# A change to a kernel

A Trainium2 kernel in Tile. Each change is traced through the code before it is run; then its result is given, and at the end why.

## The inputs

From the reference program:

~~~python
D_MODEL = 2048
BATCH = 1
SEQ = 256
DEPTH = 1
GRID_W = 64
WIN_R = 8
WIN_C = 16
ATTN_HEADS = 8
HEAD_DIM = 128
D_ATTN = ATTN_HEADS * HEAD_DIM
D_CONV = D_MODEL // 2
CONV_WIDTH = 31
CONV_PAD = CONV_WIDTH // 2
D_FF = -(-8 * D_MODEL // (3 * 256)) * 256
EPS = 1e-6
IN_SPLITS = [D_ATTN, D_ATTN, D_ATTN, D_CONV, D_CONV, D_MODEL, D_MODEL]
N_IN = sum(IN_SPLITS)
DEPTH_2 = 2
SB_HEADS = 8
SB_HEAD_DIM = 128
SB_WIDTH = SB_HEADS * SB_HEAD_DIM
POOL_WINDOWS = (2, 4, 8, 16)
POOL_GROUPS = len(POOL_WINDOWS)
POOL_WIDTH = D_MODEL - SB_WIDTH
POOL_GROUP_DIM = POOL_WIDTH // POOL_GROUPS
MIX_WIDTH = SB_WIDTH + POOL_WIDTH
EVEN_IN = 4 * SB_WIDTH + 2 * POOL_WIDTH
BLOCK_Q = 128
RWKV_HEAD_DIM = 64
RWKV_HEADS = D_MODEL // RWKV_HEAD_DIM
DECAY_LORA = 96
ICLR_LORA = 96
GN_EPS = 64e-5
L2_EPS = 1e-12
LN_EPS = 1e-5
DEEPNORM_ALPHA = (2 * DEPTH_2) ** 0.25
DEEPNORM_BETA = (8 * DEPTH_2) ** -0.25
N_EVEN = (DEPTH_2 + 1) // 2
N_ODD = DEPTH_2 // 2
_drawn_inputs = setup_inputs
def setup_inputs(seed=0):
    out = dict(first_inputs(seed))
    for name, value in second_inputs(seed + 1).items():
        if name != "x":
            out[name + "_2"] = value
    return out
def setup_inputs(seed=0):
    import zlib
    import numpy as np
    out = dict(_drawn_inputs(seed))
    spreads = {}
    factors = {'conv_ln_b': 3.09,
     'od_w1_2': 8.0,
     'od_w2_2': 8.0,
     'od_a0_2': 7.508,
     'od_k_k_2': 30.801,
     'od_k_a_2': 5.575,
     'od_gn_w_2': 6.726,
     'od_gn_b_2': 25.154}
    for name, (base, spread) in spreads.items():
        noise = np.random.default_rng([zlib.crc32(name.encode()), seed]).standard_normal(out[name].shape)
        drawn = base * np.exp(spread * noise) if base else spread * noise
        out[name] = __import__('jax').numpy.asarray(drawn.astype(out[name].dtype))
    for name, factor in factors.items():
        out[name] = (out[name] * factor).astype(out[name].dtype)
    return out
~~~

## The kernel

This version passes the check below. Parts that the changes do not touch are left out, as marked.

~~~python
import math
from collections import deque
from contextlib import ExitStack
import concourse.bass as bass
import concourse.tile as tile
from concourse import mybir
F32 = mybir.dt.float32
F32R = mybir.dt.float32r
AF = mybir.ActivationFunctionType
ALU = mybir.AluOpType
AX = mybir.AxisListType
P = 128
# ... lines 13 to 29 left out
class Mega:
    def __init__(self, ctx, tc, a, out):
        self.ctx, self.tc, self.nc, self.a, self.out = ctx, tc, tc.nc, a, out
        self.bg, self.loads, self.ready = [], deque(), deque()
        self.cp = ctx.enter_context(tc.tile_pool(name="const", bufs=1))
# ... lines 35 to 64 left out
    def ahead(self, make, first, wait, n=KT, fetch=None):
        X = [make(k) for k in range(first)]
        items = [lambda: None] * (2 * wait) + self.fetching(lambda k: X.append(make(k)), first, n, fetch)
        self.spread(items, len(items) / 2)
        return X
    def fetching(self, make, first, n, fetch):
        def go(k):
            def run():
                for i in range(k if k == first else k + 2, min(k + 3, n)):
                    if fetch:
                        fetch(i)
                if k >= first:
                    make(k)
            return run
        return [go(k) for k in range(first, n)]
# ... lines 80 to 115 left out
    def ws(self, W, col0, X, evac):
# ... lines 117 to 119 left out
        for k0 in range(0, kt, 2):
            wh, wl = self.next_w(W, col0, k0)
            for n in range(4):
                c = slice(n * P, n * P + P)
                o = ps[n][:, :T]
                for kk in range(2):
                    k = k0 + kk
                    x = X[k]
                    nc.tensor.matmul(o, wh[:, kk, c], x[:, 0], start=k == 0, stop=False)
                    nc.tensor.matmul(o, wh[:, kk, c], x[:, 1], start=False, stop=False)
                    nc.tensor.matmul(o, wl[:, kk, c], x[:, 0], start=False, stop=k == kt - 1)
# ... lines 131 to 133 left out
    def ts(self, W, col0, X, evac, tiles=None):
# ... lines 135 to 137 left out
        for k0 in range(k1, k2, 2):
            wh, wl = self.next_w(W, col0, k0)
            for t in range(2):
                c = slice(t * P, t * P + P)
                for kk in range(2):
                    k = k0 + kk
                    x = X[k - k1]
                    nc.tensor.matmul(ps[t], x[:, 0, c], wh[:, kk], start=k == k1, stop=False)
                    nc.tensor.matmul(ps[t], x[:, 0, c], wl[:, kk], start=False, stop=False)
                    nc.tensor.matmul(ps[t], x[:, 1, c], wh[:, kk], start=False, stop=k == k2 - 1)
# ... lines 148 to 204 left out
        st = self.sp1.tile([P, nblk, P], F32, name="vst")
# ... lines 206 to 509 left out
    def even(self, X):
# ... lines 511 to 520 left out
        last = {}
# ... lines 522 to 534 left out
        for c in range(2):
            def ev_v(t, ps, c=c):
                last["v"] = nc.scalar.activation(out=v[:, t, c * 512:c * 512 + 512], in_=ps, func=AF.Copy)
# ... lines 538 to 540 left out
        def head(h):
# ... lines 542 to 557 left out
            def s2():
# ... lines 559 to 568 left out
                last["exp"] = nc.scalar.activation(out=z, in_=z, func=AF.Exp)
# ... lines 570 to 600 left out
        with self.tc.issue_after(last["v"].ins):
# ... lines 602 to 614 left out
        for g2 in range(2):
            wh, wl = self.next_w("ev_w_pool_2", 0, 4 * g2)
            for g in range(2):
                for n in range(2):
                    ps = self.acc()[:, :T]
                    c = slice(n * P, n * P + P)
                    for kk in range(2):
                        x = pooled[4 * g2 + 2 * g + kk]
                        wi = 2 * g + kk
                        nc.tensor.matmul(ps, wh[:, wi, c], x[:, 0], start=kk == 0, stop=False)
                        nc.tensor.matmul(ps, wh[:, wi, c], x[:, 1], start=False, stop=False)
                        nc.tensor.matmul(ps, wl[:, wi, c], x[:, 0], start=False, stop=kk == 1)
# ... lines 627 to 629 left out
        with self.tc.issue_after(last["exp"].ins):
# ... lines 631 to 666 left out
    def odd(self, stats):
# ... lines 668 to 738 left out
        def lora(i, w1, w2, func, evac):
# ... lines 740 to 762 left out
            def first(k):
# ... lines 764 to 787 left out
            for k in range(KT):
                out += [first(k)] + ([prep(k + 2)] if k + 2 < KT else [])
# ... lines 790 to 819 left out
        kctx = ExitStack()
        kp = kctx.enter_context(self.tc.tile_pool(name="proj", bufs=1))
        def w4(name):
            return kp.tile([P, 4, 4, CH + 1], F32, tag="w4", name=name, bufs=9)
        def t4(name):
            return w4(name).rearrange("p a b c -> p (a b c)")[:, :1024]
        v64 = lambda t: t.rearrange("p (n s) -> p n s", s=CH)
        v44 = lambda t: t.rearrange("p (n c s) -> p n c s", n=4, c=4)
        def store(j, role, t, src):
            for cp in range(2):
                nc.sync.dma_start(out=spill[j][:, cp, role, t], in_=v44(src)[:, :, 2 * cp:2 * cp + 2, :])
        def k_post(j, kr, kk, first):
            st = {}
            csg = cs[j // 2][:, 4 * (j % 2):4 * (j % 2) + 4]
            ag = aa[j // 2][:, 4 * (j % 2):4 * (j % 2) + 4].rearrange("p n t -> p (n t)")
            def norm():
                st["rn"] = sq = t4("sq")
                nc.scalar.activation(out=sq, in_=kk, func=AF.Square)
                rs = self.sp.tile([P, 16], F32, tag="rs", name="rs", bufs=2)
                self.head_sums(rs, sq)
                nc.vector.tensor_scalar(out=rs, in0=rs, scalar1=1e-24, scalar2=None, op0=ALU.max)
                nc.gpsimd.tensor_tensor(out=rs, in0=rs, in1=self.mhalf, op=ALU.pow)
                st["rs"] = rs
            def spread_norm():
                rb = t4("rb")
                nc.scalar.activation(out=v64(rb), in_=st["rs"].unsqueeze(2).broadcast_to((P, 16, CH)), func=AF.Copy)
                for q in range(2):
                    ps = self.aux()
                    for n in range(2):
                        for t in range(2):
                            c = t * 512 + (2 * q + n) * P
                            nc.tensor.transpose(ps[:, n * T + t * P:n * T + t * P + P], rb[:, c:c + P], self.ident)
                    c = slice(q * 512, q * 512 + 512)
                    nc.vector.tensor_tensor(out=kk[:, c], in0=ps, in1=kk[:, c], op=ALU.mult)
            def decays():
                st["e"], st["ei"] = e65, ei = w4("e65"), t4("ei")
                nc.scalar.activation(out=e65, in_=csg, func=AF.Exp, scale=-DECAY)
                nc.scalar.activation(out=v44(ei), in_=csg[:, :, :, 1:], func=AF.Exp, scale=DECAY)
                nc.gpsimd.tensor_copy(pc[:, 4 * j:4 * j + 4, :], e65[:, :, :, CH])
                st["r"] = rr = t4("rl")
                dma(out=rr, in_=rd[j])
            def row_a():
                e16 = st["e"].rearrange("p n c s -> p (n c) s")
                st["at"] = at = st["rn"]
                nc.vector.scalar_tensor_tensor(out=v64(at), in0=v64(kk), scalar=-1.0, in1=e16[:, :, 0:CH],
                                               op0=ALU.mult, op1=ALU.mult)
            def row_r():
                e16 = st["e"].rearrange("p n c s -> p (n c) s")
                nc.gpsimd.tensor_tensor(out=v64(st["r"]), in0=v64(st["r"]), in1=e16[:, :, 1:], op=ALU.mult)
            def row_b():
                nc.vector.tensor_tensor(out=kk, in0=kk, in1=ag, op=ALU.mult)
                nc.vector.tensor_tensor(out=kk, in0=kk, in1=st["ei"], op=ALU.mult)
            def row_k1():
                for n in range(4):
                    c = slice(n * T, n * T + T)
                    nc.gpsimd.tensor_scalar(out=ag[:, c], in0=ag[:, c], scalar1=-1.0,
                                            scalar2=self.v1("k_a", 4 * j + n), op0=ALU.add, op1=ALU.mult)
            def row_k2():
                nc.vector.scalar_tensor_tensor(out=kr, in0=ag, scalar=1.0, in1=kr, op0=ALU.add, op1=ALU.mult)
                nc.vector.tensor_tensor(out=kr, in0=kr, in1=st["ei"], op=ALU.mult)
            def blocks(cp):
                def go():
                    ps = self.aux().rearrange("p (u s) -> p u s", u=8)
                    for h2, hs in enumerate(HALF):
                        for u in range(8):
                            i = u % 4 * 4 + 2 * cp + u // 4
                            nc.tensor.matmul(ps[hs, u], v64(kk)[hs, i], v64(st["at"])[hs, i], start=True, stop=True)
                    st["mt", cp] = mt = kp.tile([P, 8, CH], F32, tag="mt", name="mt", bufs=2)
                    nc.vector.tensor_tensor(out=mt, in0=ps, in1=gmask[:, 0, 0:CH].unsqueeze(1).broadcast_to((P, 8, CH)),
                                            op=ALU.mult)
                return go
            def store_m(cp):
                def go():
                    for h2 in range(2):
                        for b in range(2):
                            o = h2 * 64 + b * 32
                            nc.sync.dma_start(
                                out=md[j // 2][j % 2, h2, b, cp * 8:cp * 8 + 8].rearrange("u s t -> s u t"),
                                in_=st["mt", cp][o:o + 32, :, b * 32:b * 32 + 32])
                return go
# ... lines 900 to 908 stand in the diff
            def ev_k(n, ps, i, kr=kr, kk=kk):
                c = slice(n * T, n * T + T)
                nc.scalar.activation(out=kr[:, c], in_=ps, func=AF.Copy)
                nc.scalar.activation(out=kk[:, c], in_=ps, func=AF.Copy, scale=self.v1("k_k", i + n))
            if j == 3:
                Xv = mix(3)
            self.ws("od_w_k_2", 512 * j, Xk, lambda n, ps, j=j: ev_k(n, ps, 4 * j))
            if q:
                self.flush(q)
            items, late = k_post(j, kr, kk, late)
            q = self.spread(items + (late if j == 3 else []), 7 if j < 3 else 12)
        vall = self.h
        inverted, wait = set(), [lambda: None]
        def inverse(s):
            st = {}
            def load():
                st["t"] = t = pp.tile([P, 3, 32, 32], F32, tag="xg", name="inv32")
                nc.sync.dma_start(out=t[:, 0], in_=md[s].rearrange("g h b u s t -> (g h b u) s t"))
                nc.gpsimd.memset(t[:, 1], 0.0)
                diag = t[:, 1].rearrange("p s t -> p (s t)")[:, 0:1024:33]
                nc.gpsimd.memset(diag, 1.0)
            def column(i):
                def go():
                    m, x, w = (st["t"][:, n] for n in range(3))
                    n = 31 - i
                    w = w.rearrange("p s t -> p (s t)")[:, :n * (i + 1)].rearrange("p (s j) -> p s j", s=n)
                    nc.vector.tensor_tensor(out=w, in0=m[:, i, i + 1:].unsqueeze(2).broadcast_to((P, n, i + 1)),
                                            in1=x[:, i:i + 1, 0:i + 1].broadcast_to((P, n, i + 1)), op=ALU.mult)
                    nc.vector.tensor_tensor(out=x[:, i + 1:, 0:i + 1], in0=x[:, i + 1:, 0:i + 1], in1=w, op=ALU.add)
                return go
            def store():
                inverted.add(s)
                nc.sync.dma_start(out=xd32[s].rearrange("g h b u s t -> (g h b u) s t"), in_=st["t"][:, 1])
            return [load, *wait] + [column(i) for i in range(31)] + 4 * wait + [store]
        def store_v(t, c):
            nc.sync.dma_start(out=vd[t * P:t * P + P, c], in_=vall[:, t, c])
        def product_v(j):
            def ev_v(t, ps):
                c = slice(j * 512, j * 512 + 512)
                nc.scalar.activation(out=vall[:, t, c], in_=ps, func=AF.Copy)
                if t == 0:
                    self.spread(2 * wait + [lambda: store_v(0, c), lambda: store_v(1, c)], 4)
            self.ts("od_w_v_2", 512 * j, Xv, ev_v)
        iq = 11 * wait + inverse(0) + 6 * wait + [lambda: load_inverses(0), *wait, lambda: load_inverses(1)] + inverse(1)
        self.spread(iq, len(iq) / 2.3)
        product_v(0)
        product_v(1)
        self.flush(q)
        kctx.close()
        sctx = ExitStack()
        rp = sctx.enter_context(self.tc.tile_pool(name="scan", bufs=1))
        gnw = rp.tile([P, KT, CH], F32, name="gnw")
        gnb = rp.tile([P, KT, CH], F32, name="gnb")
        def load_gain(t, name, h2):
            r0 = VCOL[name]
            nc.sync.dma_start(out=t[HALF[1 - h2]], in_=a["vecs"][r0:r0 + KT, HALF[h2]].unsqueeze(0)
                              .broadcast_to((64, KT, CH)))
        xn = [rp.tile([P, KT, CH], F32, name=f"xn{i}") for i in range(2)]
        for t in xn:
            nc.gpsimd.memset(t, 0.0)
        ov = self.h.rearrange("p t (n s) -> p (t n) s", s=CH)
        def r4(tag, name, shape=(4, CH), bufs=4):
            return rp.tile([P, *shape], F32, tag=tag, name=name, bufs=bufs)
        def bank(n=CH):
            return self.aux()[:, :4 * n].rearrange("p (u s) -> p u s", s=n)
        def bc4(x):
            return x.unsqueeze(2).broadcast_to((P, 4, CH))
        PAIRS = [(h2, HALF[h2], HALF[1 - h2], p) for h2 in range(2) for p in range(4)]
        state = [None] * NG
        def load_inverses(j):
            assert j // 2 in inverted
            for h2 in range(2):
                for b in range(2):
                    o = h2 * 64 + b * 32
                    nc.sync.dma_start(out=xn[j % 2][o:o + 32, :, b * 32:b * 32 + 32],
                                      in_=xd32[j // 2][j % 2, h2, b].rearrange("u s t -> s u t"))
        def unit(j, c):
            st = {}
            col = (slice(0, 64), slice(64, 128))
            def load():
# ... lines 989 to 1092 left out
            def norm():
# ... lines 1094 to 1108 left out
            return load, gram, pre, join, seq_s, seq_u, seq_o, norm, norm2
# ... lines 1110 to 1227 left out
    def schedule(self, stages):
# ... lines 1229 to 1231 left out
        def all_cols(name, n=2048, first=0, **kw):
            cols(name, *range(first, first + n, 512), **kw)
        if "mix" in stages:
            cols("w_in", 3072, 4096, 3584, 4608)
            all_cols("w_in", 3072)
            all_cols("w_in", first=5120)
            all_cols("w_attn_o")
            all_cols("w_in", first=7168)
# ... lines 1240 to 1319 left out
~~~

## The check

Each version is built for the chip and then run in the instruction-level simulator with its race detector on. The run must end, and the outputs must be finite and agree with the reference within bounds. A version can fail by a data race, a semaphore race, a deadlock, NaN or inf, wrong values, a read of memory that it has not written, or a refusal by the build. The simulator fills memory that was never written with NaN and refuses most reads of bytes that still belong to an earlier tile. Tile gives a tile its slot at its first write; tiles of one tag take their slots in the order in which the code first writes them, while other ready work may be reordered; a deadlock over slots is found when the kernel is built. The race detector takes semaphore waits and drains, with what follows from them, as order. Queue order serves between TensorE's matmuls and transposes, except in the row-tile case below; on another engine it does not order a compute instruction's write after an earlier compute instruction's read, whatever the distance. It also counts as data races, when nothing orders them, two engines on one PSUM bank and 32-partition quadrant, reads included; two matmuls from different row tiles of one tiling mode into one bank and quadrant; and two Pool instructions in which different Q7 cores both read or both write the same 16 partitions, the cores being counted from each operand's start partition. A wait on an engine's compute instruction covers its earlier compute instructions. Most reads of SBUF or PSUM bytes last written under another tensor's name are refused, padding included.

## Change 1, to the kernel above

~~~diff
--- before.py
+++ after.py
@@ -900,9 +900,10 @@
             def put(role, t, src):
                 return lambda: store(j, role, t, src())
             last = put(1, 1, lambda: kr)
-            return [norm, *first, decays, spread_norm, row_r, row_a, row_b, put(0, 0, lambda: st["at"]), row_k1,
-                    blocks(0), put(1, 0, lambda: st["r"]), blocks(1), put(0, 1, lambda: kk), store_m(0),
-                    row_k2, store_m(1)], [last]
+            wait = lambda: None
+            return [norm, *first, decays, row_r, wait, wait, spread_norm, row_a, row_b, row_k1,
+                    put(1, 0, lambda: st["r"]), blocks(0), put(0, 0, lambda: st["at"]), blocks(1),
+                    put(0, 1, lambda: kk), store_m(0), row_k2, store_m(1)], [last]
         q, late = None, []
         for j in range(NG):
             kr, kk = t4("kr"), t4("kk")
~~~

### Trace

1. Hunk, line by line.
   - `wait = lambda: None` is a new local in `k_post`, and two of these empty items enter the list. They touch no buffer.
   - `row_r` moves in front of `spread_norm`. It touches the `rl` and `e65` tiles (tag `w4`).
   - `put(0, 0, ...at)` moves from after `row_b` to after `blocks(0)`. It touches `sq`/`at` and `spill[j]` role 0.
   - `put(1, 0, ...r)` moves ahead of `blocks(0)`. It touches `rl` and `spill[j]` role 1.
   - `row_k1` now directly follows `row_b`.
   - The item count without `first` goes from 15 to 17. `late` adds one for j ≥ 1, and at j = 3 `items + late` is 19.

2. Does every `st` key exist before use? `decays` sets `st["e"]`, `st["ei"]` and `st["r"]`, and `row_r` still follows it. `norm` sets `st["rn"]` and `st["rs"]`. `row_a` sets `st["at"]` and precedes both `blocks` and the `at` store. `blocks(cp)` sets `st["mt", cp]` before `store_m(cp)`. All keys hold.

3. Does `row_r` need anything from `spread_norm`? It multiplies `st["r"]` by `e16[:, :, 1:]`. `spread_norm` writes `rb`, PSUM and `kk`. The two sets are disjoint. `rl` is filled by `dma(out=rr, in_=rd[j])` and `e65` by a ScalarE Exp. Both are ordinary tile writes, so Tile emits the waits. Pool may stall sooner on that DMA, which costs only time. The operands are the same SBUF tiles as before.

4. `row_a` overwrites the `sq` tile with `at`. Could a reader of the squares come later? `self.head_sums(rs, sq)` is in `norm`, well before. `spread_norm` reads only `rs`. No later reader remains.

5. Does the delayed `at` store read changed bytes? After `row_a`, the tile is only read, by the stationary/moving operands of `blocks`. The same holds for `st["r"]` after `row_r`. For `kk`, the writers are `ev_k`, `spread_norm` and the two instructions of `row_b`; `blocks` and `put(0, 1)` come after them. So each `spill` role gets its final value.

6. `row_k1` changes `ag` in place on Pool, while `row_b` reads `ag` on VectorE. The order `row_b`, `row_k1`, `row_k2` is retained, with the write-after-read in program order for Tile to guard. Pool neighbours: `row_r` and `row_k1` both start at partition 0 over full tiles, and the Trainium skill on GPSIMD gives core k the partitions 16k to 16k+15, so their core mapping agrees.

7. Slots of `w4`, bufs=9. First writes in a group: `kr`, `kk`, `sq`, `e65`, `ei`, `rl`, `rb`. `decays` precedes `spread_norm` in both versions, so the order is unchanged.
   - j = 0 uses seven slots, leaving two for the next `kr` and `kk`, even if some items of group 0 are still pending when `ev_k` runs.
   - j = 1: `flush(q)` precedes the new `norm`, so only the old `kr` is held over, until `first`. Held: old `kr`, new `kr`, `kk`, then `sq`; four of nine.
   - j = 3: no further `kr`/`kk` follow, and `late` is appended.
   `rl` lasting slightly differently changes no peak: at most 7 + 2.

8. `mt` has bufs=2, and two tiles per group. Group j+1's `blocks(0)` comes after group j's `store_m(0)` because of the flush. No cycle.

9. PSUM: `spread_norm` takes two `aux()` tiles and each `blocks` takes one, each drained by VectorE in the same item. Item order among them is unchanged.

10. Does the longer list let `inverse` read `md` early? `md[0]` comes from j = 0 and 1; `flush(q)` in trip 2 ends group 1 before `iq` exists. For `md[1]`, the `load` of `inverse(1)` has index 11 + 38 + 6 + 3 = 58, behind `load_inverses(0)` at 55. That item indexes `xn`, bound only after `self.flush(q)` and `kctx.close()`, so in the passing code it runs after them. `iq` is untouched, so its pacing stays; group 3's 19 items have been emitted by then. The body of `spread` is left out, but the flush bounds the last item.

11. Does the new `wait` collide with `inverted, wait = set(), [lambda: None]`? The new one is local to `k_post`, whose printed inner functions never read `wait`; the outer list serves `inverse` and `iq`. As list elements the lambdas are callables without arguments, like the others.

12. Forecast: a pass. The riskiest moved access is `row_r` ahead of `spread_norm`; `st["r"] = rr = t4("rl")` with its DMA in the earlier `decays` closes it. The remaining risk lies in the unseen pacing of background items.

Verdict before the run: it passes the check (chance of passing: 92 in 100).

### Result

The version passed the check.

## Why change 1 passed

A near version produced NaN or inf:

~~~text
NonfiniteError: dt.float32@h_76_set+512:[[4096, 128], [1, 256]]_acted has 5191 nonfinite elements, 15.8416748046875%
~~~

From that version to this one:

~~~diff
--- before.py
+++ after.py
@@ -902,5 +902,5 @@
             last = put(1, 1, lambda: kr)
             wait = lambda: None
-            return [norm, *first, decays, row_r, wait, wait, spread_norm, row_a, row_k1, row_b,
+            return [norm, *first, decays, row_r, wait, wait, spread_norm, row_a, row_b, row_k1,
                     put(1, 0, lambda: st["r"]), blocks(0), put(0, 0, lambda: st["at"]), blocks(1),
                     put(0, 1, lambda: kk), store_m(0), row_k2, store_m(1)], [last]
~~~

The easiest place to break was the shared tile `ag`. `row_b` needs the raw value: `nc.vector.tensor_tensor(out=kk, in0=kk, in1=ag, op=ALU.mult)`. `row_k1` overwrites the same tile with (ag − 1)·k_a through `out=ag[:, c], in0=ag[:, c], scalar1=-1.0`, and `row_k2` then uses that overwritten form. The list entry `row_a, row_b, row_k1,` keeps the raw read ahead of the overwrite. Tile then orders the Pool write after the VectorE read.

The near version has `row_a, row_k1, row_b,` and nothing else differs. There `kk` is multiplied by (ag − 1)·k_a, an ordered but wrong operand, so no race arises. That `kk` goes into `blocks`, whose product `store_m` puts in `md` for the 32 by 32 inversion, and into `put(0, 1, lambda: kk)` for the scan. Growth there to inf or NaN is likely the route to the message: 5191 of 128 × 256 = 32768 elements nonfinite, about 15.84 percent, in a tensor named `h_76_set`. The message names neither the growth nor the operand. The deciding rule is the code's own data order.

The other moves are safe: `row_r` shares no tile with `spread_norm`, and both `put` items follow the last write of their source.

On a chip. No chip run of this version is shown, and a pass in the simulator leaves that open.

The trace in hindsight. Step 6 decided it: it says `row_b` reads `ag`, `row_k1` changes it in place, and "The order `row_b`, `row_k1`, `row_k2` is retained". It treats this as a hazard for Tile to guard and does not say that the reverse order would give `row_b` a different operand; step 12 then names `row_r` as the riskiest access, though the near version's fault lies between `row_b` and `row_k1`. The counts hold on recount: 15 to 17 items, 19 at the last group, 38 items per `inverse`, its second `load` at index 58. Step 4's words that `spread_norm` "reads only `rs`" are too narrow, since it also reads `kk` and `rb`, but it does not read the squares, so the step's conclusion stands; Step 10 leans on the left-out body of `spread` and on the passing kernel's pacing, step 4 on the left-out `head_sums`; the run settles both for the simulator.

To carry over. When list items that share an in-place tile are reordered, write down which value of the tile (raw or overwritten) each reader needs and check that the new order still gives it; Tile's ordering protects whatever order the code writes, even a wrong one.
